# A change to a kernel

A Trainium2 kernel in raw Bass. Each change is traced through the code before it is run; then its result is given, and at the end why.

## The inputs

From the reference program:

~~~python
D_MODEL = 1024
BATCH = 1
SEQ = 256
DEPTH = 1
CONV_C = 1024
CONV_W = 31
FOX_HEADS = 16
FOX_HD = 64
FOX_W = FOX_HEADS * FOX_HD
Q_BLOCK = 128
IN_SPLITS = (CONV_C, CONV_C, FOX_W, FOX_W, FOX_W, FOX_HEADS, D_MODEL, D_MODEL)
IN_COLS = sum(IN_SPLITS)
PEER_HEADS = 8
PEER_NKEYS = 128
PEER_EXPERTS = PEER_NKEYS * PEER_NKEYS
PEER_DK = 256
PEER_TOPK = 16
PEER_CHUNK = 128
EPS = 1e-6
NEG = -1e30
MEM_LEN = 256
MIX_WIDTH = 768
N_BRANCHES = 3
RNN_BLOCKS = 8
RNN_BLOCK = MIX_WIDTH // RNN_BLOCKS
RNN_CONV = 4
LRU_C = 8.0
GLA_HEADS = 4
GLA_DK = MIX_WIDTH // 2 // GLA_HEADS
GLA_DV = MIX_WIDTH // GLA_HEADS
GLA_LOW_RANK = 16
GLA_NORMALIZER = 16.0
GLA_CHUNK = 64
MEM_HEADS = 4
MEM_HEAD_DIM = MIX_WIDTH // MEM_HEADS
D_FF = 3 * D_MODEL
FFN_CONV = 3
IN_SPLITS_2 = (MIX_WIDTH, GLA_HEADS * GLA_DK, GLA_HEADS * GLA_DK, GLA_HEADS * GLA_DV,
             GLA_HEADS * GLA_DV, GLA_LOW_RANK, MEM_HEADS * MEM_HEAD_DIM, N_BRANCHES * D_MODEL)
N_IN = sum(IN_SPLITS_2)
def setup_inputs(seed=0):
    out = dict(first_inputs(seed))
    for name, value in second_inputs(seed + 1).items():
        if name != "x":
            out[name + "_2"] = value
    return out
def setup_inputs(seed=0):
    import zlib
    import numpy as np
    out = dict(_drawn_inputs(seed))
    spreads = {}
    factors = {'norm_mix_2': 3.541,
     'rnn_conv_b_2': 23.264,
     'rg_b_a_2': 200.0,
     'rg_b_x_2': 64.0,
     'gla_b_decay_2': 21.751,
     'gla_norm_2': 8.0,
     'mem_norm_2': 8.0,
     'norm_ffn_2': 12.233,
     'ffn_conv_b_2': 24.776,
     'final_norm_2': 23.399}
    for name, (base, spread) in spreads.items():
        noise = np.random.default_rng([zlib.crc32(name.encode()), seed]).standard_normal(out[name].shape)
        drawn = base * np.exp(spread * noise) if base else spread * noise
        out[name] = __import__('jax').numpy.asarray(drawn.astype(out[name].dtype))
    for name, factor in factors.items():
        out[name] = (out[name] * factor).astype(out[name].dtype)
    return out
~~~

## The kernel

This version passes the check below. Parts that the changes do not touch are left out, as marked.

~~~python
from contextlib import ExitStack
import math
import numpy as np
import concourse.bass as bass
from concourse import mybir
F32 = mybir.dt.float32
F32R = mybir.dt.float32r
BF16 = mybir.dt.bfloat16
U32 = mybir.dt.uint32
ALU = mybir.AluOpType
ACT = mybir.ActivationFunctionType
AX = mybir.AxisListType
P = 128
T = 256
TT = T // P
D = 1024
KD = D // P
EPS = 1e-6
NEG = -1e30
TILE = 1024
RAW = 2
BANKS = 4
CW = 256
# ... lines 24 to 27 left out
PH, NK, DK, TOPK = 8, 128, 256, 16
HALVES = 2 * PH
# ... lines 30 to 36 left out
C96 = 96
K96 = MW // C96
RNN_CONV = 4
GH, GDK, GDV, LOW = 4, 96, 192, 16
# ... lines 41 to 55 left out
PCOL = {}
# ... lines 57 to 69 left out
        self.index = index
        self.raw = raw
        self.bank = bank
        self.split = split
        self.landing = {}
        self.last = {}
        self.bank_use = 0
        self.tenant = 0
def plan_chunks():
    plan, order = {}, []
    landings, holder, bank_uses = {}, {}, [0] * BANKS
    banked_so_far, splits, tenant = 0, 0, 0
    def section(name, count, banked=True, split=True, tiles=(0, 1)):
        nonlocal banked_so_far, splits, tenant
        plan[name] = []
        for _ in range(count):
            c = Chunk(len(order), len(order) % RAW, banked_so_far % BANKS, splits if split else None)
            for v in tiles:
                at = (c.raw, v)
                landings[at] = landings.get(at, 0) + 1
                c.landing[v], c.last[v] = landings[at], holder.get(at)
                holder[at] = c
            if banked:
                bank_uses[c.bank] += 1
                c.bank_use = bank_uses[c.bank]
                banked_so_far += 1
            c.tenant = tenant
            if split:
                splits += 1
                tenant = c.index + 1
            order.append(c)
            plan[name].append(c)
# ... lines 102 to 106 left out
    for name in ("conv_out", "fox_out", "mix_out"):
        section(name, 4)
    section("peer_q", 8)
# ... lines 110 to 117 stand in the diff
                        ("gate1", 4), ("branch1", 4), ("gate2", 4), ("branch2", 4), ("out2", 4)):
        section(name, count)
# ... lines 120 to 122 left out
def build(nc, t):
    plan, order = plan_chunks()
    ctx = ExitStack()
    with ctx:
        def sb(name, shape, dt=F32):
            return ctx.enter_context(nc.sbuf_tensor(name, shape, dt))
        def sem(name):
            return ctx.enter_context(nc.semaphore(name))
        gemm = [ctx.enter_context(nc.psum_tensor(f"gemm{i}", [P, 512], F32)) for i in range(BANKS)]
        aux = [ctx.enter_context(nc.psum_tensor(f"aux{i}", [P, 512], F32)) for i in range(4)]
        def pair(bank, rows=P):
            return bank[0:rows, :].rearrange("p (n t) -> p n t", n=2)
        raw = [[sb(f"raw{r}{v}", [P, TILE]) for v in range(2)] for r in range(RAW)]
        w_hi = [sb(f"w_hi{v}", [P, TILE], F32R) for v in range(2)]
        w_lo = [sb(f"w_lo{v}", [P, TILE], F32R) for v in range(2)]
        xres = sb("xres", [P, KD, T])
        h_hi = sb("h_hi", [P, KD, T], F32R)
        with nc.sbuf_tensor("mem_sq", [P, KD, T], F32) as mem_sq:
            pass
        h_lo = sb("h_lo", [P, KD, T], F32R)
        std = sb("std", [P, T])
        rstd = sb("rstd", [P, T])
# ... lines 145 to 155 stand in the diff
        y_lo = sb("y_lo", [P, KD, T], F32R)
        m_lo = sb("m_lo", [P, KD, T], F32R)
# ... lines 158 to 162 left out
        def carver(base, start=0):
            at = [start]
# ... lines 165 to 179 left out
        sq = carve(KD, T)
        zc = carve(KD, PADC + T)
        zv = carve(KD, T)
# ... lines 183 to 189 left out
        carve = carver(big, AFTER_X)
        s_sb = carve(2, T)
# ... lines 192 to 197 stand in the diff
        act_peer = big[:, :].rearrange("p (i t) -> p i t", t=T)
        carve = carver(big, 64 * T)
# ... lines 200 to 221 left out
        memT = small[:, 0:KD * T].rearrange("p (k t) -> p k t", t=T)
# ... lines 223 to 226 left out
        out_b = carve(K96, T, rows=C96)
        mk = carve(K96, T, rows=C96)
        xr = carve(K96, T, rows=C96)
        zq = carve(GH, T, rows=GDK)
        zk = carve(GH, T, rows=GDK)
# ... lines 232 to 255 left out
        a_parts = (x_hi[0:C96], f_hi[0:C96, third[0], :])
        b_parts = (x_lo[0:C96], f_hi[0:C96, third[1], :])
        c_parts = (f_hi[0:C96, third[2], :], f_lo[0:C96, third[1], :])
        m_parts = (x_hi, m_lo)
# ... lines 260 to 271 left out
        yout = carve(KD, T)
        landed = [[sem(f"landed{r}{v}") for v in range(2)] for r in range(RAW)]
        hi_ready = [sem(f"hi_ready{v}") for v in range(2)]
        lo_ready = [sem(f"lo_ready{v}") for v in range(2)]
        hi_used = [sem(f"hi_used{v}") for v in range(2)]
        tile_done = [sem(f"tile_done{v}") for v in range(2)]
        evacuated = [sem(f"evacuated{i}") for i in range(BANKS)]
        (x_in, params_in, consts, squared, sumsq, stdev, rstd_done, normed, h_ready, h_rounded, h_split,
         y_rounded, y_split, ob_rounded, ob_split,
         dve_step, f_logit, f_abs, f_exp, f_soft, c_ready, conv_done, mean_ready, centered,
         ln_squared, ln_sumsq, ln_std, ln_scaled, ln_sig, conv_act, gates_on,
         scores_ready, scores_moved, negmax_ready, exp_done, probs_ready, pT_psum, pT_ready, pv_done,
         ob_ready, mix_ready) = [sem(n) for n in (
             "x_in params_in consts squared sumsq stdev rstd_done normed h_ready h_rounded h_split y_rounded y_split ob_rounded ob_split "
             "dve_step f_logit f_abs f_exp f_soft c_ready conv_done mean_ready centered "
             "ln_squared ln_sumsq ln_std ln_scaled ln_sig conv_act gates_on "
# ... lines 288 to 296 stand in the diff
        planes_used = [sem(f"planes_used{b}") for b in range(2)]
        (mem_in, rg_in, wdec_in, pads2, rnn_conv, rg_psum, rg_moved, lam_abs, lam_exp, lam_ln, lam_ready,
# ... lines 299 to 304 left out
         ffn_pads, ffn_conv, ffn_gelu, ffn_act, ffn_rounded, ffn_split, x4_done, stored) = [sem(n) for n in (
# ... lines 306 to 309 left out
             "o_sumsq o_std out_b_done sg_sig gate0_on outa_rounded outa_split outb_rounded outb_split outc_rounded outc_split "
             "m_rounded m_split "
# ... lines 312 to 318 stand in the diff
        def by_k(tile, m, rows=P, n=KD):
            return tile[0:rows, 0:n * m].rearrange("p (k m) -> p k m", m=m)
        def taken(eng, c, it=0):
            eng.wait_ge(tile_done[1], it * BANKS + (c.index + 1))
        def moved(eng, chunks):
            for b in sorted({c.bank for c in chunks}):
                eng.wait_ge(evacuated[b], max(c.bank_use for c in chunks if c.bank == b))
        def subtract(eng, c, it=None, tiles=(0, 1), n=TILE):
            for v in tiles:
                if it is None:
                    eng.wait_ge(hi_ready[v], c.split + 1)
                    if c.tenant:
                        eng.wait_ge(tile_done[v], c.tenant)
                else:
                    eng.wait_ge(hi_ready[v], it * BANKS + (c.split + 1))
                    eng.wait_ge(tile_done[v], it * BANKS + c.index)
# ... lines 335 to 341 stand in the diff
        HALF = P // 4
        ROUTED = 5
# ... lines 344 to 350 stand in the diff
                if last is not None and last.split is not None:
                    sp.wait_ge(lo_ready[v], last.split + 1)
                elif last is not None:
                    sp.wait_ge(tile_done[v], last.index + 1)
                dst = raw[c.raw][v][0:rows, 0:math.prod(src.shape[1:])]
                if len(src.shape) == 3:
                    dst = dst.rearrange("p (k n) -> p k n", n=src.shape[2])
                sp.dma_start(dst, src).then_inc(landed[c.raw][v], 16)
            def columns(name, w, first, m, rows=P):
                for i, c in enumerate(plan[name]):
                    for n, v in enumerate(c.landing):
                        at = first + (len(c.landing) * i + n) * m
# ... lines 363 to 425 left out
            up = t["w_up_2"].rearrange("(k p) (v n) -> p v k n", p=P, v=2)
            looped("up", lambda n, v: up[:, v, :, n * P:(n + 1) * P] if isinstance(n, int)
                   else up[:, v, :, bass.ds(n * P, P)])
            for i, c in enumerate(plan["down"]):
                pr, g = divmod(i, 3)
# ... lines 431 to 439 stand in the diff
            pool.memset(zeros[:, :], 0.0).then_inc(consts, 1)
            pool.memset(epsc[:, :], EPS).then_inc(consts, 1)
            pool.memset(zc[:, :, 0:PADC], 0.0).then_inc(consts, 1)
            pool.iota(iota[:, :], [[1, P]], base=0, channel_multiplier=0,
                      allow_small_or_imprecise_dtypes=True).then_inc(consts, 1)
            pool.memset(ident[:, :], 0.0).then_inc(consts, 1)
            pool.memset(mask, 0.0).then_inc(consts, 1)
            pool.memset(sel, 0.0).then_inc(consts, 1)
# ... lines 448 to 456 left out
            def sections(first, last):
                for c in order[plan[first][0].index:plan[last][-1].index + 1]:
                    if c.split is not None:
                        subtract(pool, c, n=floats[c.index])
# ... lines 461 to 467 left out
            planes(plan["ev"][0], ITS // 2, (1,))
            for b in range(2):
# ... lines 470 to 481 stand in the diff
            for hp in range(2):
                part = sT[hp * GCHUNK:(hp + 1) * GCHUNK].rearrange("p h n i -> p (h n) i")
# ... lines 484 to 488 left out
            pool.wait_ge(h_split, 16)
            pool.memset(ub[:, :, :, 0:2], 0.0).then_inc(ffn_pads, 1)
            with pool.Fori(0, KF // BANKS) as it:
                for c in plan["up"][:BANKS]:
                    subtract(pool, c, it)
            sections("down", "down")
# ... lines 495 to 530 stand in the diff
                w = by_k(raw[c.raw][1], m)
                for k in range(KD):
                    mm = pe.matmul(gemm[c.bank][0:m, 0:T], w[:, k, :], src[:, k, :],
                                   start=(k == 0), stop=(k == KD - 1))
# ... lines 535 to 541 stand in the diff
                        for k in range(KD // 2):
                            mm = pe.matmul(pair(gemm[c.bank])[:, tt, :],
                                           x[:, v * KD // 2 + k, tt * P:(tt + 1) * P], w[:, k, :],
                                           start=(begins and tt == k == 0), stop=(ends and k == KD // 2 - 1),
# ... lines 546 to 583 stand in the diff
                mm = pe.matmul(aux[3][:, 0:T], ones[:, :], sq[:, k, :], start=(k == 0), stop=(k == KD - 1))
# ... lines 585 to 619 left out
            for u in range(UNITS + 3):
                if u < UNITS:
                    scores(u)
                if 2 <= u < UNITS + 2:
# ... lines 624 to 644 stand in the diff
            moved(pe, plan["peer_q"])
            for g in range(TT * 4):
                tt, h0 = divmod(4 * g, HALVES)
                if g >= 4:
                    pe.wait_ge(keys_moved, g - 3)
                for i in range(4):
                    v, at = divmod(h0 + i, HALVES // 2)
# ... lines 652 to 687 left out
            def expert_values(c, it):
                for v in range(2):
                    pe.wait_ge(hi_ready[v], it * BANKS + (c.split + 1))
                    steps = ((w_hi, a_hi, a_rounded), (w_hi, a_lo, a_split), (w_lo, a_hi, lo_ready[v]))
                    for w, a, ready in steps:
# ... lines 693 to 697 left out
                        if a is a_lo:
                            mm.then_inc(hi_used[v], 1)
                    mm.then_inc(tile_done[v], 1)
            with pe.Fori(0, ITS // 2) as it:
                for s in range(BANKS):
                    gate_planes(1, s, it)
                    expert_values(plan["ev"][s], it)
# ... lines 705 to 711 stand in the diff
            for b in range(4):
# ... lines 713 to 731 stand in the diff
            moved(pe, plan["dec"])
# ... lines 733 to 805 left out
            for n in range(NCH - 1):
                lo = (n % 2) * GCHUNK
                for half in range(2):
# ... lines 809 to 812 left out
                    if n == 2:
                        pe.wait_ge(states_done, half + 1)
                    for i in range(2):
                        h = 2 * half + i
                        mm = pe.matmul(bank[0:GDK, i * GDV:(i + 1) * GDV],
                                       kendT[lo:lo + GCHUNK, n // 2, h, :],
# ... lines 819 to 827 stand in the diff
                for parity in range(2):
# ... lines 829 to 849 left out
            for h0 in range(0, GH, 2):
# ... lines 851 to 857 stand in the diff
            for c in plan["gate2"]:
                product(c, P)
# ... lines 860 to 873 stand in the diff
                for v in range(2):
                    for w, x, ready in ((w_hi, f_hi, hi_ready), (w_hi, f_lo, hi_ready), (w_lo, f_hi, lo_ready)):
                        pe.wait_ge(ready[v], c.split + 1)
                        for k in range(KD):
                            mm = pe.matmul(pair(aux[pr])[:, v, :], w[v][:, k * P:(k + 1) * P], x[:, g * KD + k, :],
                                           start=(g == v == k == 0 and w is w_hi and x is f_hi),
                                           stop=(g == 2 and w is w_lo and k == KD - 1), skip_group_check=True)
# ... lines 881 to 898 stand in the diff
                    part = slice(2 * q, 2 * q + 2)
                    act.wait_ge(h_ready, 4 * j + q + 1)
                    act.activation(h_hi[:, part, :], sq[:, part, :], ACT.Copy).then_inc(h_rounded, 1)
            def round_parts(dst, src, signal, parts=2):
                n = KD // parts
                for i in range(parts):
                    act.activation(dst[:, n * i:n * i + n, :], src[:, n * i:n * i + n, :], ACT.Copy).then_inc(signal, 1)
# ... lines 906 to 908 left out
            def round_tile(c, v, it=0):
# ... lines 910 to 914 left out
                act.activation(w_hi[v][0:rows, 0:n], raw[c.raw][v][0:rows, 0:n], ACT.Copy).then_inc(hi_ready[v], 1)
            ahead = [0]
            def look_ahead(upto):
                for c in order[ahead[0]:upto + 1]:
                    if c.split is not None:
                        round_weights(c)
                ahead[0] = max(ahead[0], upto + 1)
            def evacuate(c, out, src, func=ACT.Copy, **kw):
# ... lines 923 to 930 stand in the diff
            round_h(0)
# ... lines 932 to 936 left out
            act.wait_ge(params_in, 16)
# ... lines 938 to 982 left out
            for u in range(UNITS + 4):
# ... lines 984 to 990 left out
                if u >= 7 and u % 4 == 3:
# ... lines 992 to 995 left out
                    act.activation(x_hi[:, i, :], ob[:, i, :], ACT.Copy).then_inc(ob_rounded, 1)
                if u - 1 in CONV_STEPS:
                    look_ahead(plan["conv_out"][CONV_STEPS.index(u - 1)].index + 1)
# ... lines 999 to 1014 stand in the diff
                evacuate(c, qp[:, 2 * i:2 * i + 2, :], pair(gemm[c.bank]))
            for g in range(TT * 4):
                tt, h0 = divmod(4 * g, HALVES)
# ... lines 1018 to 1032 left out
            def value_steps(first, its):
                with act.Fori(0, its) as it:
                    for s in range(first, first + BANKS):
                        c = plan["ev"][s + 1]
                        round_acts(c, bass.ds(it * 2 * BANKS + 2 * (s + 1), 2), it)
                        round_weights(c, it)
# ... lines 1039 to 1061 left out
            squares(memT, mem_sq)
            value_steps(3 * HALF // 2, ITS // 4 - 1)
# ... lines 1064 to 1071 stand in the diff
                if i == 0:
                    deviation(3)
                    act.wait_ge(normed, 2)
# ... lines 1075 to 1163 left out
            for i, c in enumerate(plan["zg"]):
                look_ahead(c.index + 1)
                taken(act, c)
                act.activation(sg[:, 2 * i:2 * i + 2, :], pair(gemm[c.bank], C96), ACT.Sigmoid).then_inc(sg_sig, 1)
            moved(act, plan["gate0"])
            act.activation(gate, gate, ACT.Sigmoid).then_inc(gate0_on, 1)
            act.wait_ge(rnn_done, 1)
# ... lines 1171 to 1177 stand in the diff
            def gate_evac(b, i):
                c = plan[f"gate{b}"][i]
                look_ahead(c.index + 1)
                if b == 1:
                    moved(act, plan["branch0"][i:i + 1])
                else:
                    act.wait_ge(merge_done, i + 1)
                evacuate(c, gate[:, 2 * i:2 * i + 2, :], pair(gemm[c.bank]), ACT.Sigmoid)
            for h0 in range(0, GH, 2):
                for h in (h0, h0 + 1):
                    for parity in range(2):
                        bank = aux[2 * (h % 2) + parity][0:C96, 0:T].rearrange("p (v n i) -> p v n i", v=2, n=TT)
# ... lines 1190 to 1204 stand in the diff
            for i in range(4):
                if i < 3:
                    look_ahead(plan["branch2"][i + 1].index)
# ... lines 1208 to 1217 stand in the diff
            def up_to_sbuf(c, b, n, it=0):
                taken(act, c, it)
                if not isinstance(n, int) or n >= 2:
                    act.wait_ge(ffn_conv, n - 1)
                act.activation(ub[:, b, :, 2:], pair(gemm[c.bank]), ACT.Copy).then_inc(evacuated[c.bank], 1)
# ... lines 1223 to 1242 left out
                for s in range(BANKS):
                    up_step(s, it * BANKS + s, it)
            ffn_gelus((KF - 1) % 2, KF - 1)
# ... lines 1246 to 1254 stand in the diff
            def step(ins):
                count[0] += 1
                ins.then_inc(dve_step, 1)
# ... lines 1258 to 1277 stand in the diff
                for k in range(KD):
                    ins = dve.scalar_tensor_tensor(sq[:, k, :], xres[:, k, :], par(gain, k), rstd[:, :],
                                                   ALU.mult, ALU.mult)
                    if k % 2:
                        ins.then_inc(h_ready, 1)
# ... lines 1283 to 1286 left out
            def rest_parts(dst, src, part_hi, rounded, split, parts=2):
                n = KD // parts
                for i in range(parts):
                    part = slice(n * i, n * i + n)
                    dve.wait_ge(rounded, i + 1)
                    dve.tensor_tensor(dst[:, part, :], src[:, part, :], part_hi[:, part, :],
                                      ALU.subtract).then_inc(split, 1)
# ... lines 1294 to 1470 left out
            def hots(half, s, it):
                b = s % 2
                tokens = bass.ds(it * (BANKS * GROUP) + GROUP * s, GROUP)
                def along(tile, n):
                    return tile.unsqueeze(2).to_broadcast([P, GROUP, n])
                keys1 = iota[:, half * P // 2:(half + 1) * P // 2].unsqueeze(1).to_broadcast([P, GROUP, P // 2])
                dve.tensor_tensor(hot, keys1, along(e1T[:, tokens], P // 2), ALU.is_equal).then_inc(hot_ready, 1)
                dve.tensor_tensor(hot2[:, b], iota[:, :].unsqueeze(1).to_broadcast([P, GROUP, P]),
                                  along(e2T[:, tokens], P), ALU.is_equal)
                dve.wait_ge(hot_ready, it * BANKS + (half * HALF + s + 1))
                for part in range(3):
                    ins = dve.tensor_tensor(hot1[:, b, part], hot, along(gate_parts[:, part, tokens], P // 2), ALU.mult)
                ins.then_inc(hots_ready[b], 1)
            def apply_gates(half, s, it):
                b = s % 2
                dve.wait_ge(planes_ready[b], it * 2 + (half * HALF // 2 + s // 2 + 1))
                part = act_peer[:, half * P // 2:(half + 1) * P // 2,
                                bass.ds(it * (BANKS * GROUP) + GROUP * s, GROUP)]
                dve.tensor_tensor(part, part, aux[b][:, :].rearrange("p (t i) -> p i t", t=GROUP),
                                  ALU.mult).then_inc(planes_used[b], 1)
            def subtract_acts(c, plane, it):
# ... lines 1492 to 1507 stand in the diff
                    hots(0, s, it)
                    subtract(dve, plan["u"][HALF + s], it, (0,))
                    apply_gates(0, s, it)
            moved(dve, plan["u"])
# ... lines 1512 to 1519 stand in the diff
                dve.tensor_tensor(part, part, pair(gemm[b]), ALU.add).then_inc(x2_done, 1)
            dve.wait_ge(x2_done, BANKS)
            normalise(3, xres, xres, "normf_g")
            dve.wait_ge(normed, 2)
# ... lines 1524 to 1724 left out
            for pr in range(4):
                c = plan["down"][3 * pr + 2]
                taken(dve, c)
# ... lines 1728 to 1734 stand in the diff
    v = np.moveaxis(v, 1, 0).reshape(rows, -1)
# ... lines 1736 to 1764 left out
    t["yT"] = nc.dram_tensor("yT", (D, T), F32, kind="ExternalOutput").ap()
# ... lines 1766 to 1768 left out
~~~

## The check

Each version is built for the chip and then run in the instruction-level simulator with its race detector on. The run must end, and the outputs must be finite and agree with the reference within bounds. A version can fail by a data race, a semaphore race, a deadlock, NaN or inf, wrong values, a read of memory that it has not written, or a refusal by the build. The simulator fills memory that was never written with NaN and refuses most reads of bytes that still belong to an earlier tile.

## Change 1, to the kernel above

~~~diff
--- before.py
+++ after.py
@@ -110,8 +110,8 @@
     section("keys", 1, banked=False, split=False)
     section("u", P // 2)
     section("ev", P // 2, banked=False)
-    section("mem_k", 4, split=False)
-    section("mem_v", 3, split=False)
+    section("mem_k", 4)
+    section("mem_v", 3)
     section("z_rnn", 4)
     section("dec", 1, split=False, tiles=(1,))
     for name, count in (("zq", 2), ("zk", 2), ("zv", 3), ("zmq", 4), ("gate0", 4), ("zg", 4), ("branch0", 4),
@@ -145,11 +145,14 @@
         params = sb("params", [P, NPAR])
         ones = sb("ones", [P, P])
         ident = sb("ident", [P, P])
-        zeros = sb("zeros", [P, P])
+        zeros = sb("zeros", [P, P], BF16)
         iota = sb("iota", [P, P])
         keep = sb("keep", [P, T])
         epsc = sb("epsc", [P, 1])
-        small = sb("small", [P, 15 * T])
+        with nc.sbuf_tensor("small", [P, 15 * T], F32) as small:
+            pass
+        mem_lo = sb("mem_lo", [P, KD, T], F32R)
+        sb("small_rest", [P, 7 * T])
         with nc.sbuf_tensor("big", [P, P * T], F32) as big:
             pass
         y_hi = sb("y_hi", [P, KD, T], F32R)
@@ -192,6 +195,7 @@
         p_sb = carve(2, T)
         pT_sb = carve(2, T)
         ob = carve(KD, T)
+        x_sq = zv
         ga = carve(KD, T)
         gb = carve(KD, T)
         nmax, rsum, rrec = [carve(HEADS * QB) for _ in range(3)]
@@ -288,9 +292,9 @@
              "scores_ready scores_moved negmax_ready exp_done probs_ready pT_psum pT_ready pv_done "
              "ob_ready mix_ready").split()]
         (keys_scored, keys_moved, topk_done, gate_exp, gates_ready, routed_psum, routed,
-         a_rounded, a_split, x2_done, experts_done) = [sem(n) for n in (
+         mem_rounded, mem_split, a_rounded, a_split, x2_done, experts_done) = [sem(n) for n in (
              "keys_scored keys_moved topk_done gate_exp gates_ready routed_psum routed "
-             "a_rounded a_split x2_done experts_done").split()]
+             "mem_rounded mem_split a_rounded a_split x2_done experts_done").split()]
         hot_ready = sem("hot_ready")
         hots_ready = [sem(f"hots_ready{b}") for b in range(2)]
         planes_ready = [sem(f"planes_ready{b}") for b in range(2)]
@@ -312,7 +316,7 @@
              "ms_psum ms_max ms_exp ms_probs mpT_psum mpT_moved mo_psum mo_moved merge_done "
              "ffn_pads ffn_conv ffn_gelu ffn_act ffn_rounded ffn_split x4_done stored").split()]
         N_CONSTS = 12
-        GATE_STEPS, CONV_STEPS = (3, 6, 9, 12), (16, 20, 24, 28)
+        GATE_STEPS, CONV_STEPS = (3, 7, 11, 15), (19, 23, 27, 31)
         def par(name, col=0, rows=P, n=1):
             c = PCOL[name] + col
             return params[0:rows, c:c + n]
@@ -335,7 +339,7 @@
                 rows = tile_rows.get(c.index, P)
                 eng.tensor_tensor(w_lo[v][0:rows, 0:n], raw[c.raw][v][0:rows, 0:n], w_hi[v][0:rows, 0:n],
                                   ALU.subtract).then_inc(lo_ready[v], 1)
-        NARROW = {name: KD * C96 for name in ("z_rnn", "zq", "zk", "zg", "zmq")}
+        NARROW = {name: KD * C96 for name in ("mem_k", "z_rnn", "zq", "zk", "zg", "zmq")}
         floats = {c.index: NARROW.get(name, TILE) for name, chunks in plan.items() for c in chunks}
         tile_rows = {c.index: C96 for name in ("branch0", "branch1", "branch2") for c in plan[name]}
         ITS = P // (2 * BANKS)
@@ -344,7 +348,9 @@
         block = ctx.enter_context(nc.Block())
         @block.sync
         def _(sp):
-            sp.dma_start(xres[:, :, :], t["xT"].rearrange("(k p) t -> p k t", p=P)).then_inc(x_in, 16)
+            for n in range(4):
+                part = slice(2 * n, 2 * n + 2)
+                sp.dma_start(xres[:, part, :], t["xT"].rearrange("(k p) t -> p k t", p=P)[:, part, :]).then_inc(x_in, 16)
             sp.dma_start(params[:, :], t["params"]).then_inc(params_in, 16)
             def load(c, v, src, rows=P):
                 last = c.last[v]
@@ -431,9 +437,11 @@
                 for v in range(2):
                     cols = slice((2 * pr + v) * P, (2 * pr + v + 1) * P)
                     load(c, v, t["w_down_2"][g * D:(g + 1) * D, cols].rearrange("(k p) n -> p k n", p=P))
-            sp.wait_ge(normed, 3)
-            sp.dma_start(t["yT"].rearrange("(k p) t -> p k t", p=P), yout[:, :, :]).then_inc(stored, 16)
-            sp.wait_ge(stored, 16)
+            for n in range(4):
+                part = slice(2 * n, 2 * n + 2)
+                sp.wait_ge(normed, 2 + n + 1)
+                sp.dma_start(t["yT"].rearrange("(k p) t -> p k t", p=P)[:, part, :], yout[:, part, :]).then_inc(stored, 16)
+            sp.wait_ge(stored, 4 * 16)
         @block.gpsimd
         def _(pool):
             pool.memset(ones[:, :], 1.0).then_inc(consts, 1)
@@ -470,12 +478,15 @@
                 pool.wait_ge(planes_used[b], HALF + 1)
             pool.dma_start(memT, t["memT"].rearrange("(k p) t -> p k t", p=P)).then_inc(mem_in, 16)
             planes(plan["ev"][HALF], ITS // 2, (1,))
+            subtract(pool, plan["mem_k"][0], n=floats[plan["mem_k"][0].index])
             pool.wait_ge(x2_done, BANKS)
             pool.dma_start(rwa, t["rg_w_a_2"].rearrange("h i j -> i h j")).then_inc(rg_in, 16)
             pool.dma_start(rwx, t["rg_w_x_2"].rearrange("h i j -> i h j")).then_inc(rg_in, 16)
             pool.dma_start(wdec, t["gla_w_decay_2"].rearrange("l (h d) -> l h d", h=GH)).then_inc(wdec_in, 16)
             pool.memset(zr[:, :, 0:RNN_CONV - 1], 0.0).then_inc(pads2, 1)
-            sections("z_rnn", "zg")
+            for c in plan["mem_k"][1:]:
+                subtract(pool, c, n=floats[c.index])
+            sections("mem_v", "zg")
             for v in range(2):
                 pool.wait_ge(lo_ready[v], plan["zg"][-1].split + 1)
             pool.wait_ge(gla_scores_moved, 1)
@@ -495,36 +506,30 @@
         @block.tensor
         def _(pe):
             def product(c, m, it=None, x=(h_hi, h_lo), rows=P, ready=None):
-                if it is not None:
+                for v in range(2):
+                    product_tile(c, v, m, it, x, rows, ready)
+            def product_tile(c, v, m, it=None, x=(h_hi, h_lo), rows=P, ready=None):
+                if v == 1:
+                    pass
+                elif it is not None:
                     pe.wait_ge(evacuated[c.bank], it + (c.bank_use - 1))
                 elif c.bank_use > 1:
                     pe.wait_ge(evacuated[c.bank], c.bank_use - 1)
                 chunks = 0 if it is None else it * BANKS
-                for v in range(2):
-                    out = pair(gemm[c.bank], m)[:, v, :]
-                    pe.wait_ge(hi_ready[v], chunks + (c.split + 1))
-                    w = by_k(w_hi[v], m, rows)
-                    for n, act_part in enumerate(x):
-                        for k in range(KD):
-                            if ready is not None and v == 0 and k % 2 == 0:
-                                pe.wait_ge((h_rounded, h_split)[n], ready + k // 2 + 1)
-                            mm = pe.matmul(out, w[:, k, :], act_part[:, k, :], start=(n == k == 0), stop=False)
-                    mm.then_inc(hi_used[v], 1)
-                    pe.wait_ge(lo_ready[v], chunks + (c.split + 1))
-                    w = by_k(w_lo[v], m, rows)
+                out = pair(gemm[c.bank], m)[:, v, :]
+                pe.wait_ge(hi_ready[v], chunks + (c.split + 1))
+                w = by_k(w_hi[v], m, rows)
+                for n, act_part in enumerate(x):
                     for k in range(KD):
-                        mm = pe.matmul(out, w[:, k, :], x[0][:, k, :], start=False, stop=(k == KD - 1))
-                    mm.then_inc(tile_done[v], 1)
-            def plain_product(c, m, src, rows=P):
-                if c.bank_use > 1:
-                    pe.wait_ge(evacuated[c.bank], c.bank_use - 1)
-                for v in range(2):
-                    pe.wait_ge(landed[c.raw][v], 16 * c.landing[v])
-                    w = by_k(raw[c.raw][v], m, rows)
-                    for k in range(KD):
-                        mm = pe.matmul(pair(gemm[c.bank], m)[:, v, :], w[:, k, :], src[:, k, :],
-                                       start=(k == 0), stop=(k == KD - 1))
-                    mm.then_inc(tile_done[v], 1)
+                        if ready and v == 0 and k % ready[3] == 0:
+                            pe.wait_ge(ready[n], ready[2] + k // ready[3] + 1)
+                        mm = pe.matmul(out, w[:, k, :], act_part[:, k, :], start=(n == k == 0), stop=False)
+                mm.then_inc(hi_used[v], 1)
+                pe.wait_ge(lo_ready[v], chunks + (c.split + 1))
+                w = by_k(w_lo[v], m, rows)
+                for k in range(KD):
+                    mm = pe.matmul(out, w[:, k, :], x[0][:, k, :], start=False, stop=(k == KD - 1))
+                mm.then_inc(tile_done[v], 1)
             def narrow(c, m, src):
                 pe.wait_ge(landed[c.raw][1], 16 * c.landing[1])
                 pe.wait_ge(evacuated[c.bank], c.bank_use - 1)
@@ -535,7 +540,7 @@
                     if k == 0:
                         mm.then_inc(tile_done[0], 1)
                 mm.then_inc(tile_done[1], 1)
-            def by_token(c, src=None):
+            def by_token(c, x=(h_hi, h_lo)):
                 pe.wait_ge(evacuated[c.bank], c.bank_use - 1)
                 def part(x, w, v, begins=False, ends=False):
                     for tt in range(TT):
@@ -546,38 +551,37 @@
                                            skip_group_check=True)
                     return mm
                 for v in range(2):
-                    if c.split is None:
-                        pe.wait_ge(landed[c.raw][v], 16 * c.landing[v])
-                        part(src, by_k(raw[c.raw][v], CW, n=KD // 2), v, v == 0, v == 1).then_inc(tile_done[v], 1)
-                        continue
                     pe.wait_ge(hi_ready[v], c.split + 1)
                     w = by_k(w_hi[v], CW, n=KD // 2)
-                    part(h_hi, w, v, begins=(v == 0))
-                    part(h_lo, w, v).then_inc(hi_used[v], 1)
+                    part(x[0], w, v, begins=(v == 0))
+                    part(x[1], w, v).then_inc(hi_used[v], 1)
                     pe.wait_ge(lo_ready[v], c.split + 1)
-                    part(h_hi, by_k(w_lo[v], CW, n=KD // 2), v, ends=(v == 1)).then_inc(tile_done[v], 1)
-            def sum_squares(i):
-                for k in range(KD):
-                    if k % 4 == 0:
-                        pe.wait_ge(squared, 2 * i + k // 4 + 1)
-                    part = (mem_sq if i == 2 else sq)[:, k, :]
-                    mm = pe.matmul(aux[3][:, 0:T], ones[:, :], part, start=(k == 0), stop=(k == KD - 1))
-                mm.then_inc(sumsq, 1)
+                    part(x[0], by_k(w_lo[v], CW, n=KD // 2), v, ends=(v == 1)).then_inc(tile_done[v], 1)
+            def sum_pair(i, n, src=sq, bank=aux[3]):
+                pe.wait_ge(squared, 4 * i + n + 1)
+                for k in (2 * n, 2 * n + 1):
+                    mm = pe.matmul(bank[:, 0:T], ones[:, :], src[:, k, :], start=(k == 0), stop=(k == KD - 1),
+                                   skip_group_check=True)
+                if n == 3:
+                    mm.then_inc(sumsq, 1)
+            def sum_squares(i, src=sq):
+                for n in range(4):
+                    sum_pair(i, n, src)
             pe.wait_ge(consts, N_CONSTS)
             sum_squares(0)
             for j in range(4):
                 for c in plan[f"conv_in{j}"]:
-                    product(c, P, ready=0 if c.index == 0 else None)
+                    product(c, P, ready=(h_rounded, h_split, 0, 2) if c.index == 0 else None)
             narrow(plan["f"][0], HEADS, sq)
             for c in plan["q"] + plan["k"]:
                 product(c, P)
             for c in plan["v"]:
                 by_token(c)
+            product(plan["ga"][0], P)
             pe.wait_ge(conv_done, 1)
             for k in range(KD):
                 mm = pe.matmul(aux[2][:, 0:T], ones[:, :], zv[:, k, :], start=(k == 0), stop=(k == KD - 1))
             mm.then_inc(mean_ready, 1)
-            product(plan["ga"][0], P)
             product(plan["ga"][1], P)
             pe.wait_ge(ln_squared, 2)
             for k in range(KD):
@@ -624,21 +628,23 @@
                     turn_probs(u - 2)
                 if u >= 3:
                     values(u - 3)
-                if u in GATE_STEPS:
-                    product(plan["gb"][GATE_STEPS.index(u)], P)
-                if u in CONV_STEPS:
-                    if u == CONV_STEPS[0]:
-                        pe.wait_ge(y_split, 2)
-                    product(plan["conv_out"][CONV_STEPS.index(u)], P, x=(y_hi, y_lo))
+                for v, at in enumerate((u + 2, u)):
+                    if at in GATE_STEPS:
+                        product_tile(plan["gb"][GATE_STEPS.index(at)], v, P)
+                    if at in CONV_STEPS:
+                        if u + 2 == CONV_STEPS[0]:
+                            pe.wait_ge(y_split, 2)
+                        product_tile(plan["conv_out"][CONV_STEPS.index(at)], v, P, x=(y_hi, y_lo))
             pe.wait_ge(ob_split, KD)
             for c in plan["fox_out"]:
                 product(c, P, x=(x_hi, x_lo))
-            pe.wait_ge(y_split, 2 + 4)
-            for c in plan["mix_out"]:
-                product(c, P, x=(y_hi, y_lo))
-            sum_squares(1)
+            for i, c in enumerate(plan["mix_out"]):
+                product(c, P, x=(y_hi, y_lo), ready=(y_rounded, y_split, 2, 2) if i == 0 else None)
+                if i:
+                    sum_pair(1, i - 1, x_sq)
+            sum_pair(1, 3, x_sq)
             for c in plan["peer_q"]:
-                product(c, P, ready=4 if c is plan["peer_q"][0] else None)
+                product(c, P, ready=(h_rounded, h_split, 4, 2) if c is plan["peer_q"][0] else None)
             kc = plan["keys"][0]
             for v in range(2):
                 pe.wait_ge(landed[kc.raw][v], 16 * kc.landing[v])
@@ -705,7 +711,7 @@
             with pe.Fori(0, ITS // 4) as it:
                 for c in plan["ev"][HALF:HALF + BANKS]:
                     expert_values(c, it)
-            sum_squares(2)
+            sum_squares(2, mem_sq)
             with pe.Fori(0, ITS // 4) as it:
                 for c in plan["ev"][3 * HALF // 2:3 * HALF // 2 + BANKS]:
                     expert_values(c, it)
@@ -713,19 +719,18 @@
                 pe.matmul(gemm[b][:, :], zeros[:, :],
                           zeros[:, :].unsqueeze(1).to_broadcast([P, 4, P]), start=False, stop=True,
                           skip_group_check=True).then_inc(experts_done, 1)
-            pe.wait_ge(normed, 1)
+            pe.wait_ge(mem_split, 2)
             for i, c in enumerate(plan["mem_k"]):
                 pe.wait_ge(x2_done, c.bank + 1)
-                plain_product(c, C96, memT)
+                product(c, C96, x=(h_lo, mem_lo))
                 if i == 0:
                     sum_squares(3)
                 if i == 2:
                     sum_squares(4)
             for c in plan["mem_v"]:
-                by_token(c, memT)
-            pe.wait_ge(h_split, 12)
+                by_token(c, (h_lo, mem_lo))
             for c in plan["z_rnn"]:
-                product(c, C96)
+                product(c, C96, ready=(h_rounded, h_split, 8, 2) if c is plan["z_rnn"][0] else None)
             narrow(plan["dec"][0], LOW, sq)
             for c in plan["zq"] + plan["zk"]:
                 product(c, C96)
@@ -819,9 +824,6 @@
                                        vg[lo:lo + GCHUNK, n // 2, h * GDV:(h + 1) * GDV],
                                        start=True, stop=True)
                     mm.then_inc(states_psum, 1)
-            pe.wait_ge(outa_split, 2)
-            for c in plan["branch0"]:
-                product(c, P, x=a_parts, rows=C96)
             pe.wait_ge(gla_masked, 2)
             pe.wait_ge(states_done, 2 + GH * (NCH - 2))
             def gla_out(h):
@@ -851,7 +853,10 @@
                 for i, stage in enumerate((gla_out, gla_sumsq)):
                     stage(h0)
                     stage(h0 + 1)
-                    product(plan["gate1"][h0 + i], P)
+                    pe.wait_ge(outa_split, 2)
+                    product(plan["branch0"][h0 + i], P, x=a_parts, rows=C96)
+            for c in plan["gate1"]:
+                product(c, P)
             pe.wait_ge(outb_split, 2)
             for c in plan["branch1"]:
                 product(c, P, x=b_parts, rows=C96)
@@ -860,14 +865,16 @@
             pe.wait_ge(outc_split, 2)
             for c in plan["branch2"]:
                 product(c, P, x=c_parts, rows=C96)
-            pe.wait_ge(m_split, 4)
-            for c in plan["out2"]:
-                product(c, P, x=m_parts)
-            sum_squares(5)
+            for i, c in enumerate(plan["out2"]):
+                product(c, P, x=m_parts, ready=(m_rounded, m_split, 0, 2) if i == 0 else None)
+                if i:
+                    sum_pair(5, i - 1)
+            sum_pair(5, 3)
             pe.wait_ge(h_split, 16)
             with pe.Fori(0, KF // BANKS) as it:
                 for c in plan["up"][:BANKS]:
                     product(c, P, it)
+            moved(pe, plan["up"])
             for i, c in enumerate(plan["down"]):
                 pr, g = divmod(i, 3)
                 pe.wait_ge(ffn_split, KD * (g + 1) if pr == 0 else KF)
@@ -881,18 +888,22 @@
                         if x is f_lo:
                             mm.then_inc(hi_used[v], 1)
                     mm.then_inc(tile_done[v], 1)
-            sum_squares(6)
+                if pr and g == 1:
+                    sum_pair(6, pr - 1, bank=gemm[0])
+            sum_pair(6, 3, bank=gemm[0])
         @block.scalar
         def _(act):
-            def squares(src, dst=sq):
-                for half in range(2):
-                    part = slice(4 * half, 4 * half + 4)
+            def squares(src, dst=sq, ready=None):
+                for n in range(4):
+                    part = slice(2 * n, 2 * n + 2)
+                    if ready:
+                        ready(n)
                     act.activation(dst[:, part, :], src[:, part, :], ACT.Square).then_inc(squared, 1)
-            def deviation(i):
+            def deviation(i, bank=aux[3]):
                 act.wait_ge(sumsq, i + 1)
                 if i:
                     act.wait_ge(rstd_done, i)
-                act.activation(std[:, :], aux[3][:, 0:T], ACT.Sqrt, bias=epsc[:, :],
+                act.activation(std[:, :], bank[:, 0:T], ACT.Sqrt, bias=epsc[:, :],
                                scale=1.0 / D).then_inc(stdev, 1)
             def round_h(j):
                 for q in range(4):
@@ -923,8 +934,7 @@
                 look_ahead(c.index + 1)
                 taken(act, c)
                 act.activation(out, src, func, **kw).then_inc(evacuated[c.bank], 1)
-            act.wait_ge(x_in, 16)
-            squares(xres)
+            squares(xres, ready=lambda n: act.wait_ge(x_in, 16 * (n + 1)))
             act.wait_ge(consts, N_CONSTS)
             look_ahead(0)
             deviation(0)
@@ -999,16 +1009,18 @@
                 if u in GATE_STEPS:
                     gate_raw(4 + GATE_STEPS.index(u))
             act.activation(gb, gb, ACT.Sigmoid).then_inc(gates_on, 1)
-            look_ahead(plan["mix_out"][0].index)
             act.wait_ge(tile_done[1], plan["conv_out"][-1].index + 1)
             for i in range(4):
                 part = slice(2 * i, 2 * i + 2)
+                look_ahead(plan["fox_out"][i].index + 1)
                 act.wait_ge(mix_ready, i + 1)
                 act.activation(y_hi[:, part, :], ga[:, part, :], ACT.Copy).then_inc(y_rounded, 1)
-            look_ahead(plan["peer_q"][0].index)
-            moved(act, plan["mix_out"])
-            squares(xres)
-            look_ahead(plan["peer_q"][0].index)
+            def added(name):
+                def ready(n):
+                    look_ahead(plan[name][n].index + 1)
+                    moved(act, plan[name][n:n + 1])
+                return ready
+            squares(xres, x_sq, added("mix_out"))
             deviation(1)
             round_h(1)
             for i, c in enumerate(plan["peer_q"]):
@@ -1064,8 +1076,10 @@
             deviation(2)
             last_value_steps(2 * HALF - BANKS)
             ahead[0] = plan["ev"][-1].index + 1
-            act.wait_ge(x2_done, BANKS)
-            squares(xres)
+            act.wait_ge(normed, 1)
+            round_parts(h_lo, memT, mem_rounded)
+            look_ahead(plan["mem_k"][0].index)
+            squares(xres, ready=lambda n: act.wait_ge(x2_done, n + 1))
             mem_k = plan["mem_k"]
             for i, c in enumerate(mem_k):
                 evacuate(c, mk[:, 2 * i:2 * i + 2, :], pair(gemm[c.bank], C96))
@@ -1171,7 +1185,7 @@
             round_parts(a_parts[0], out_a, outa_rounded)
             act.wait_ge(mo_moved, MH)
             round_parts(c_parts[0], out_c, outc_rounded)
-            look_ahead(plan["gate1"][0].index)
+            look_ahead(plan["branch0"][0].index)
             def by_parity(tile, h, parity):
                 return tile[0:C96, 2 * h:2 * h + 2, :].rearrange(
                     "p v (n q i) -> p v n q i", q=2, i=GCHUNK)[:, :, :, parity, :]
@@ -1190,15 +1204,17 @@
                         act.wait_ge(o_psum, 2 * h + parity + 1)
                         act.activation(by_parity(out_b, h, parity), bank, ACT.Copy).then_inc(o_moved, 1)
                         act.activation(by_parity(sq, h, parity), bank, ACT.Square).then_inc(o_squared, 1)
-                gate_evac(1, h0)
+                look_ahead(plan["branch0"][h0].index + 1)
                 for h in (h0, h0 + 1):
                     act.wait_ge(o_sumsq, h + 1)
                     act.activation(eg[:, h, :], aux[2 * (h % 2)][0:C96, 0:T], ACT.Sqrt, bias=epsc[0:C96, :],
                                    scale=1.0 / GDV).then_inc(o_std, 1)
-                gate_evac(1, h0 + 1)
-            look_ahead(plan["branch1"][0].index)
-            act.wait_ge(out_b_done, 1)
-            round_parts(b_parts[0], out_b, outb_rounded)
+                look_ahead(plan["branch0"][h0 + 1].index + 1)
+            for i in range(4):
+                if i == 3:
+                    act.wait_ge(out_b_done, 1)
+                    round_parts(b_parts[0], out_b, outb_rounded)
+                gate_evac(1, i)
             look_ahead(plan["gate2"][0].index)
             for i in range(4):
                 gate_evac(2, i)
@@ -1208,10 +1224,7 @@
                 act.wait_ge(merge_done, 4 + i + 1)
                 part = slice(2 * i, 2 * i + 2)
                 act.activation(x_hi[:, part, :], merged[:, part, :], ACT.Copy).then_inc(m_rounded, 1)
-            look_ahead(plan["up"][0].index)
-            moved(act, plan["out2"])
-            squares(xres)
-            look_ahead(plan["up"][0].index)
+            squares(xres, ready=added("out2"))
             deviation(5)
             round_h(3)
             act.wait_ge(ffn_pads, 1)
@@ -1246,9 +1259,8 @@
             ffn_round((KF - 1) % 2, KF - 1)
             ahead[0] = plan["down"][0].index + 1
             look_ahead(plan["down"][-1].index)
-            act.wait_ge(x4_done, 4)
-            squares(xres)
-            deviation(6)
+            squares(xres, ready=lambda n: act.wait_ge(x4_done, n + 1))
+            deviation(6, gemm[0])
         @block.vector
         def _(dve):
             count = [0]
@@ -1258,20 +1270,25 @@
             def settle(behind=0):
                 if count[0] > behind:
                     dve.wait_ge(dve_step, count[0] - behind)
-            def normalise(i, src, dst, gain):
+            def normalise(i, src, dst, gain, step_tiles=KD, beside=None):
                 dve.wait_ge(stdev, i + 1)
                 dve.reciprocal(rstd[:, :], std[:, :]).then_inc(rstd_done, 1)
                 dve.wait_ge(rstd_done, i + 1)
                 for k in range(KD):
                     ins = dve.scalar_tensor_tensor(dst[:, k, :], src[:, k, :], par(gain, k), rstd[:, :],
                                                    ALU.mult, ALU.mult)
-                ins.then_inc(normed, 1)
+                    if k % step_tiles == step_tiles - 1:
+                        ins.then_inc(normed, 1)
+                    if k % 2 and beside:
+                        beside(k // 2)
             def normalise_split(i, j, gain):
                 dve.wait_ge(stdev, i + 1)
                 dve.reciprocal(rstd[:, :], std[:, :]).then_inc(rstd_done, 1)
                 dve.wait_ge(rstd_done, i + 1)
                 def rest(q):
                     part = slice(2 * q, 2 * q + 2)
+                    if i == 4 and q == 0:
+                        taken(dve, plan["mem_v"][-1])
                     dve.wait_ge(h_rounded, 4 * j + q + 1)
                     dve.tensor_tensor(h_lo[:, part, :], sq[:, part, :], h_hi[:, part, :],
                                       ALU.subtract).then_inc(h_split, 1)
@@ -1492,16 +1509,19 @@
                 dve.wait_ge(a_rounded, it * BANKS + (c.index - plan["ev"][0].index + 1))
                 dve.tensor_tensor(a_lo[:, c.raw, :, :], act_peer[:, plane, :], a_hi[:, c.raw, :, :],
                                   ALU.subtract).then_inc(a_split, 1)
+            def value_step(s, it, gates):
+                c = plan["ev"][s]
+                if gates:
+                    hots(1, s, it)
+                subtract_acts(c, bass.ds(it * 2 * BANKS + 2 * s, 2) if gates is not None
+                              else slice(2 * s, 2 * s + 2), it)
+                subtract(dve, c, it, (0,))
+                if gates:
+                    apply_gates(1, s, it)
             def value_steps(first, its, gates):
                 with dve.Fori(0, its) as it:
                     for s in range(first, first + BANKS):
-                        c = plan["ev"][s]
-                        if gates:
-                            hots(1, s, it)
-                        subtract_acts(c, bass.ds(it * 2 * BANKS + 2 * s, 2), it)
-                        subtract(dve, c, it, (0,))
-                        if gates:
-                            apply_gates(1, s, it)
+                        value_step(s, it, gates)
             moved(dve, plan["u"][:HALF])
             with dve.Fori(0, ITS // 2) as it:
                 for s in range(BANKS):
@@ -1512,8 +1532,9 @@
             value_steps(0, ITS // 2, True)
             value_steps(HALF, ITS // 4, False)
             value_steps(3 * HALF // 2, ITS // 4 - 1, False)
-            normalise(2, memT, memT, "mem_norm_2")
-            value_steps(2 * HALF - BANKS, 1, False)
+            normalise(2, memT, memT, "mem_norm_2",
+                      beside=lambda n: value_step(2 * HALF - BANKS + n, 0, None))
+            rest_parts(mem_lo, memT, h_lo, mem_rounded, mem_split)
             for b in range(BANKS):
                 dve.wait_ge(experts_done, b + 1)
                 part = xres[:, 2 * b:2 * b + 2, :]
@@ -1728,7 +1749,7 @@
                 part = xres[:, 2 * pr:2 * pr + 2, :]
                 dve.tensor_tensor(part, part, pair(aux[pr]), ALU.add).then_inc(x4_done, 1)
             dve.wait_ge(x4_done, 4)
-            normalise(6, xres, yout, "final_norm_2")
+            normalise(6, xres, yout, "final_norm_2", step_tiles=2)
 def _per_partition(v, rows=P):
     v = np.moveaxis(np.asarray(v), -1, 0)
     v = v.reshape((v.shape[0] // rows, rows) + v.shape[1:])
~~~

### Trace

1. Hunks in order.
- `mem_k` and `mem_v` become split sections.
- `zeros` becomes BF16. `mem_lo` (8T, F32R) is laid over `small`. `x_sq = zv`.
- `mem_rounded` and `mem_split` are new. GATE/CONV steps move, and `mem_k` joins NARROW.
- The xT load, the yT store and `squares` go in four parts.
- Pool subtracts `mem_k` and `mem_v`.
- PE gets `product_tile`, a four-field `ready`, and `sum_pair(i, n, src, bank)`. `plain_product` goes.
- branch0 moves into the GLA loop, and gate1 goes after it.
- PE adds `moved(pe, plan["up"])` and sums i=6 in gemm[0] inside the down loop.
- ACT's `squares` takes `ready`, `look_ahead` calls move, and h_lo receives the rounded memory.
- DVE's `normalise` gets `step_tiles` and `beside`. `rest(0)` for i=4 waits on mem_v.

2. x_in. Four DMAs add 16 each, and ACT waits 16(n+1). Can a wait of 16 be met by mixed pieces of parts 0 and 1? The Trainium skill says two DMAs in flight sharing one semaphore can fill each other's count. Here sp issues all four with no wait between them, so part 0's wait is exposed to that in principle. Whether the checker models partial increments is not shown. The suspicion stays open as a possible fault.

3. mem path. `mem_sq` shares h_lo's bytes. ACT writes h_lo only after `wait_ge(normed, 1)`. That follows stdev 3, hence sumsq 3, hence PE's reads of mem_sq. `mem_lo` lies on memT's own bytes. `rest_parts` waits `mem_rounded` i+1 before overwriting half i, which ACT has then finished reading. The subtract is elementwise over identical addresses. PE waits `mem_split` 2. These reads close.

4. Last ev steps inside `normalise(2)`. `beside(0..3)` gives s = 60..63, which are 2·32−4+n. Before it, 48 plus three trips of 4 covers 48..59. Every chunk is visited once, and plane slice 2s matches the old `bass.ds` at it=0.

5. lo_ready[0] passes from DVE to Pool at mem_k[0]. Pool's subtract waits `tile_done[0] >= c.tenant`, the last ev chunk, and PE reached that through DVE's increment. It is ordered.

6. h_lo is rewritten for i=4 after `taken(dve, plan["mem_v"][-1])`. Would this stall ACT in `round_h(2)` before mem_v is rounded? ACT lines 1075 to 1163 are left out, so it is not decided.

7. zeros in BF16: both operands of the closing matmul are `zeros`, so dtypes agree, and adding zero changes nothing.

8. mix_out. `ready=(y_rounded, y_split, 2, 2)` waits 3, 4, 5, 6 for k = 0, 2, 4, 6. y_rounded ends at 2+4=6, so it is reachable. `added("mix_out")` at n calls `look_ahead(plan[name][n].index + 1)`, so mix_out[n+1] is rounded before ACT waits for mix_out[n]. PE runs product 1, then waits squared 4·1+0+1=5, which ACT issues once mix_out[0] is moved. No cycle here: ACT interleaves rounding with squares. The same holds for out2.

9. GLA loop. PE order is gla_out(0), gla_out(1), branch0[0], gla_sumsq(0), gla_sumsq(1), branch0[1], and again for h0=2. ACT rounds branch0[0] before, branch0[1] after the moves, and branch0[2] after the std pair. At h0=2 the last call rounds gate1[0]. `gate_evac(1, 3)` rounds branch1[0]. DVE's order there is left out. The printed part is consistent.

10. normed. Normalise 2 gives 1 and normalise 3 gives 2. The final one increments at k=1, 3, 5, 7, giving 3..6. sp waits 3, 4, 5, 6.

11. Down loop, PE. `for i, c in enumerate(plan["down"])` with `pr, g = divmod(i, 3)` covers twelve chunks. Trips 0 to 3 have pr=0, or g=0 at i=3, so no sum. At i=4, pr=1 and g=1: after chunk 4's `tile_done` increments PE calls `sum_pair(6, 0, bank=gemm[0])`, whose first line is `pe.wait_ge(squared, 4 * 6 + 0 + 1)`, that is 25. Rounds 0..5 supply 24, so 25 must come from ACT's last `squares`.

12. When does ACT reach it? The unchanged lines before it are `ahead[0] = plan["down"][0].index + 1` and `look_ahead(plan["down"][-1].index)`. Then comes `squares(xres, ready=lambda n: act.wait_ge(x4_done, n + 1))`. ACT must therefore round down[1] to down[11] before its first square. Unlike `added(...)`, this lambda contains no look_ahead; all rounding stands ahead of it in the queue.

13. Can ACT round all eleven while PE stands after down[4]? Rounding reads raw, which must have landed. raw is two deep (`RAW = 2`), so down[8] needs down[6]'s slot. sp's `load` waits `lo_ready[v] >= last.split + 1` for down[6]. Pool's `subtract` of down[6] waits `tile_done[v] >= c.tenant`, which is down[5].index+1. PE performs down[5] only after `sum_pair(6, 0)`. So down[8] never lands, and ACT cannot round it from valid data. The wait on w_hi's previous reader stands in left-out `round_tile` lines and would stop ACT sooner, at down[6], since down[5]'s `hi_used` never comes. The landing wait is also in those lines, but without it raw would be read before its DMA.

14. The cycle: PE at i=4 waits squared 25; ACT, at down[6], waits for down[5]'s `hi_used`; PE has not issued down[5]. Could another engine raise squared? The printed code raises it only in ACT's `squares`. DVE's x4_done 1 follows `taken(dve, plan["down"][2])` and is available, but ACT is not there to see it. `moved(pe, plan["up"])` before the loop is met by ACT's evacuations and is not part of the cycle. The bank choice does not matter either.

15. Weighing. The shared x_in semaphore is earlier but depends on how increments are modelled; step 6 is undecided. The down-loop cycle holds on every schedule: ACT's rounding of all down chunks precedes the squares that PE now demands after down[4]. The forecast is a deadlock in the down section.

Verdict before the run: it deadlocks (chance of passing: 4 in 100).

### Result

The version failed with a semaphore race.

~~~text
SemaphoreRace: Activation (I-10467) waits for semaphore $116 x_in >= 16, which can be met by SP (I-52) (incremented it to 16) and also by SP (I-55) (incremented it to 64): on hardware the wait may pass after either.
~~~

## Trying a fix

Step 2 found it: SP's I-52 and I-55 are likely the first and fourth xT parts, both in flight on $116 x_in while I-10467 waits for 16. Each part needs its own semaphore. Steps 11 to 14's cycle is also mended, by rounding down weights between squares.

~~~diff
--- before.py
+++ after.py
@@ -296,4 +296,5 @@
              "keys_scored keys_moved topk_done gate_exp gates_ready routed_psum routed "
              "mem_rounded mem_split a_rounded a_split x2_done experts_done").split()]
+        x_parts = [x_in] + [sem(f"x_part{n}") for n in range(1, 4)]
         hot_ready = sem("hot_ready")
         hots_ready = [sem(f"hots_ready{b}") for b in range(2)]
@@ -351,5 +352,5 @@
             for n in range(4):
                 part = slice(2 * n, 2 * n + 2)
-                sp.dma_start(xres[:, part, :], t["xT"].rearrange("(k p) t -> p k t", p=P)[:, part, :]).then_inc(x_in, 16)
+                sp.dma_start(xres[:, part, :], t["xT"].rearrange("(k p) t -> p k t", p=P)[:, part, :]).then_inc(x_parts[n], 16)
             sp.dma_start(params[:, :], t["params"]).then_inc(params_in, 16)
             def load(c, v, src, rows=P):
@@ -935,5 +936,5 @@
                 taken(act, c)
                 act.activation(out, src, func, **kw).then_inc(evacuated[c.bank], 1)
-            squares(xres, ready=lambda n: act.wait_ge(x_in, 16 * (n + 1)))
+            squares(xres, ready=lambda n: act.wait_ge(x_parts[n], 16))
             act.wait_ge(consts, N_CONSTS)
             look_ahead(0)
@@ -1259,6 +1260,8 @@
             ffn_round((KF - 1) % 2, KF - 1)
             ahead[0] = plan["down"][0].index + 1
-            look_ahead(plan["down"][-1].index)
-            squares(xres, ready=lambda n: act.wait_ge(x4_done, n + 1))
+            def down_added(n):
+                look_ahead(plan["down"][min(3 * n + 4, 11)].index)
+                act.wait_ge(x4_done, n + 1)
+            squares(xres, ready=down_added)
             deviation(6, gemm[0])
         @block.vector
~~~

Each x wait now has one DMA behind it; `stored` is safe because its wait of 64 counts all four. For square n ACT rounds up to down[3n+4], the last product before PE asks for that square, so neither waits in a circle. Three semaphores are added. The main risk is a fault hidden so far: `rest(0)` waiting for mem_v, or DVE's left-out branch0 order, could still deadlock. More likely than not it passes. Chance of passing: 70 in 100.

The patched version passed the check.

The run confirms a clean pass, though the patched version was not run on a chip. The patch cures the race with one semaphore per quarter, and gives up none of the four-part loads or squares. The down hunk was not tested alone, so its need rests on the trace. "For square n ACT rounds up to down[3n+4]" fails at n = 3, where `min(3 * n + 4, 11)` stops at down[11]. The hidden deadlocks it feared did not show.

## Why change 1 failed

The deciding rule comes from the message and from the Trainium skill on DMA. Each load's 16 is made of separate increments by engines that finish independently, so a count below the total of all loads in flight does not name the quarter that has landed.

A chip could be harmed too. The skill reports stale partitions observed on trn2 when DMAs in flight shared a semaphore, and here ACT could square bytes not yet landed. Before the change, a single load of `xres` on `x_in` protected these lines.

The trace in hindsight. Step 2 quoted the right hazard and the right rule, then left it open because "Whether the checker models partial increments is not shown". Step 15 ranked it below the deadlock on that ground. The lines alone decide it: four increments of 16 without a wait between them, and waits at 16, 32 and 48 below the total of 64. The question of checker modelling was no reason to leave a chip hazard unclosed, and this wait is met at the kernel's start, long before `down`.

Steps 11 and 12 hold on the printed lines, and step 14 with the left-out `round_tile` wait of step 13. The message of the failing version reports only the race and neither bears out nor refutes that deadlock. The patched version lacks the cycle: `down_added` rounds up to down[4] before the first square, and PE needs that chunk before it asks for the square. The clean run shows that this order ends, but it is no run of the deadlock itself.

Step 6 stayed undecided because it rests on left-out ACT lines; the patched version kept that wait and ran to its end.

To carry over. When one load is cut into several DMAs on one semaphore, check every wait below the full total: unless the DMAs are ordered by waits, such a count does not name which part has landed.
